# A change to a kernel

A Trainium2 kernel in raw Bass. Each change is traced through the code before it is run; then its result is given, and at the end why.

## The inputs

From the reference program:

~~~python
D_MODEL = 1024
BATCH = 1
SEQ = 256
DEPTH = 2
N_MEM = 256
EPS = 1e-6
NEG_INF = -1e30
HEAD_DIM = 64
ROPE_DIM = HEAD_DIM // 4
ROPE_THETA = 500000.0
A_HEADS = 8
A_WIDTH = A_HEADS * HEAD_DIM
MOBA_BLOCK = 256
MOBA_TOPK = 3
MOBA_QCHUNK = 32
B_GROUPS = 8
B_WIDTH = B_GROUPS * HEAD_DIM
GMLP_CHUNK = 128
GLA_HEADS = 4
GLA_DK = (D_MODEL // 2) // GLA_HEADS
GLA_DV = D_MODEL // GLA_HEADS
GLA_LOWRANK = 16
GLA_TAU = 16.0
GLA_CHUNK = 64
X_HEADS = 4
X_HEAD_DIM = D_MODEL // X_HEADS
D_FF = -(-8 * D_MODEL // (3 * 256)) * 256
EV_IN = 3 * A_WIDTH + 2 * B_WIDTH
OD_IN = 2 * GLA_HEADS * GLA_DK + 2 * GLA_HEADS * GLA_DV
GRID_W = 64
CTX_LEN = 256
N_MIXERS = 3
N_HEADS = 16
N_KV_HEADS = 4
HEAD_DIM_2 = D_MODEL // N_HEADS
Q_PER_KV = N_HEADS // N_KV_HEADS
QKV_DIM = (N_HEADS + 2 * N_KV_HEADS) * HEAD_DIM_2
ATTN_SCALE = HEAD_DIM_2 ** -0.5
ROPE_THETA_2 = 10000.0
BLOCK_Q = 128
WINDOW = 128
NA_WIN_H = 8
NA_WIN_W = 16
N_GROUPS = 4
EXPERTS_PER_GROUP = 8
TOP_K_IN_GROUP = 2
def setup_inputs(seed=0):
    out = dict(first_inputs(seed))
    for name, value in second_inputs(seed + 1).items():
        if name != "x":
            out[name + "_2"] = value
    return out
def setup_inputs(seed=0):
    import zlib
    import numpy as np
    out = dict(_drawn_inputs(seed))
    spreads = {}
    factors = {'norm_mem_q': 6.74,
     'norm_mem_kv': 5.951,
     'ev_q_gain': 8.0,
     'ev_k_gain': 8.0,
     'ev_b_s': 3.166,
     'ev_ln_g': 4.764,
     'ev_ln_b': 8.0,
     'od_b_g': 8.0,
     'od_o_gain': 3.105,
     'xa_q_gain': 5.734,
     'xa_k_gain': 6.839,
     'b_ada_2': 2.804,
     'g_attn_2': 8.0,
     'sink_a_2': 8.0,
     'gq_b_2': 8.0,
     'gk_b_2': 8.0,
     'b_group_2': 21.111,
     'b_router_2': 7.339}
    for name, (base, spread) in spreads.items():
        noise = np.random.default_rng([zlib.crc32(name.encode()), seed]).standard_normal(out[name].shape)
        drawn = base * np.exp(spread * noise) if base else spread * noise
        out[name] = jnp.asarray(drawn.astype(out[name].dtype))
    for name, factor in factors.items():
        out[name] = (out[name] * factor).astype(out[name].dtype)
    return out
~~~

## The kernel

This version passes the check below. Parts that the changes do not touch are left out, as marked.

~~~python
from contextlib import ExitStack
import numpy as np
import concourse.bass as bass
from concourse import mybir
F32 = mybir.dt.float32
F32R = mybir.dt.float32r
I32 = mybir.dt.int32
U32 = mybir.dt.uint32
ALU = mybir.AluOpType
ACT = mybir.ActivationFunctionType
AX = mybir.AxisListType.X
P = 128
D = 1024
KD = D // P
# ... lines 15 to 24 left out
GL_HEADS, GL_DK, GL_DV, GL_CHUNK, GL_TAU = 4, 128, 256, 64, 16.0
# ... lines 26 to 32 left out
N_EXP, N_GRP, EXP_H = 32, 4, 512
ROWS = 64
CAP = 512
EMPTY = 4096
MODW = 6 * D
C_IDENT, C_POW, C_FIRST = 0, P, P + 32
C_TRIL, C_CHUNK, C_SAME, C_BEFORE, C_ONES = (C_FIRST + P * i for i in range(5))
C_WIN0 = C_FIRST + 5 * P
# ... lines 41 to 49 left out
C_ALL = C_ROW + ROWS
def shape_constants():
# ... lines 52 to 73 left out
    for t in range(2):
        tok = P * t + i
# ... lines 76 to 83 left out
class Tally:
    def __init__(self):
        self.made, self.seen, self.latest = {}, {}, None
    def up(self, sem, by=1):
        self.made[id(sem)] = self.made.get(id(sem), 0) + by
        self.latest = (sem, self.made[id(sem)])
        return sem, by
    def last(self):
# ... lines 92 to 94 left out
    def next(self, sem, n=1):
        self.seen[id(sem)] = self.seen.get(id(sem), 0) + n
        return sem, self.seen[id(sem)]
def build_program(nc, I, out):
    with ExitStack() as ctx:
        def sb(name, shape, dt=F32):
            return ctx.enter_context(nc.sbuf_tensor("sb_" + name, shape, dt))
        def sem(name):
            return ctx.enter_context(nc.semaphore(name))
        psum = ctx.enter_context(nc.psum_tensor("bank", [P, 8, NB], F32))
        bank = [psum[:, b, :] for b in range(8)]
        T0, T1, S0, S1 = 4, 5, 6, 7
# ... lines 107 to 113 left out
        def rnd(ap):
            return bass.AP(rounded[ap.tensor.name], ap.offset, ap.ap)
        def whole(ap):
            return rnd(ap).bitcast(F32)
        xs = sb("xs", [P, 4, D])
        bc = sb("bc", [P, 3, D])
        cst = sb("cst", [P, C_ALL])
        st = sb("st", [P, 256])
# ... lines 122 to 134 stand in the diff
        DR = {"raw": nc.dram_tensor("scratch_raw", [2, 2, MODW], F32, kind="Internal").ap(),
              "mod": nc.dram_tensor("scratch_mod", [2, 2, MODW], F32, kind="Internal").ap(),
              "tok": nc.dram_tensor("scratch_tokens", [512, D], F32, kind="Internal").ap(),
              "w": nc.dram_tensor("scratch_w", [512], F32, kind="Internal").ap(),
              "y": [nc.dram_tensor(f"scratch_y{l}", [1024, D], F32, kind="Internal").ap() for l in range(2)]}
        s = {n: sem(n) for n in (
            "act_back", "act_go", "act_step", "ctx_loaded", "bcx", "o_split", "dve_step", "e_ready",
            "es_ready", "fin_ready", "first_loaded", "first_half", "gla_dve", "h_ready", "idx_ready", "x1_loaded", "logits_read", "rows_zeroed", "in_loaded",
            "marks_ready", "fix_loaded", "mem_loaded", "mod_stored", "raw_stored0", "raw_stored1", "silu_ready", "ms_ready", "mul_ready", "nmax_ready", "out_done",
            "pool_step", "passed", "prep_ready", "proj_act", "steps_ready", "rstd_ready", "sil_ready",
            "small_l", "small_loaded", "stat_ready", "stat_rstd", "w_used", "x_loaded",
            "y_loaded0", "y_loaded1", "y_loaded2", "y_loaded3", "y_scaled", "y_stored", "weights_ready", "weights_stored", "weights_loaded", "y_zeroed", "own_rows", "own_w", "own_full", "w_hi", "w_lo", "x_hi", "p_ready", "bc0", "bc1", "bc2", "tok_stored0", "tok_stored1",
        )}
        landed = [sem(f"landed{i}") for i in range(LAND)]
# ... lines 149 to 155 stand in the diff
            return {n: sem(f"moe{l}_{n}") for n in names}
        moe = [loop_sems(l) for l in range(2)]
        stream = []
        first = {}
        def dense(name, w, rows, cols, order=None):
            first[name] = len(stream)
            kr = rows // P
# ... lines 163 to 204 left out
        for n in range(len(stream)):
            rows = [("ada", k) for k in modulated_before.get(n, ())]
# ... lines 207 to 230 left out
        def since(engine, signal, n):
            if not (isinstance(n, int) and n <= 0):
                engine.wait_ge(signal, n)
        def steps_less_2(engine):
            return engine.value_load(steps_i[0:1, 0:1], min_val=N_EXP // 2 - 2, max_val=CAP // ROWS * (N_EXP // 2) - 2)
        def expert_steps(engine, v, body, first=True):
# ... lines 237 to 268 left out
        def view(at, *dims):
            n = int(np.prod(dims))
            v = A[:, at:at + n]
            if len(dims) == 1:
                return v
            names = "abcde"[:len(dims)]
            return v.rearrange(f"p ({' '.join(names)}) -> p {' '.join(names)}", **dict(zip(names, dims)))
# ... lines 276 to 300 left out
        R = KV_HEADS // 2
# ... lines 302 to 323 left out
        def row_stats(l, g, kind, heads):
            at = 64 + 8 * kind + 4 * (g % 2) if l == 0 else 12 + 4 * kind + 2 * (g % 2)
            return st[:, at:at + heads]
# ... lines 327 to 335 left out
        LO_QKV0 = ((view(10240, KD, 2 * P), 0), (hT, 0))
        def low(lo, t, k0=0, k1=KD):
            v, off = lo[t // 2] if isinstance(lo[0], tuple) else lo
# ... lines 339 to 345 stand in the diff
                     view(2 * EXP_H, EXP_H).unsqueeze(1).to_broadcast([P, 2, EXP_H]))]
        place_marks = view(1536, 2, 2, 2, ROWS)
        placed = view(3 * D, D)
        places = st[:, 72:80].rearrange("p (q s) -> p q s", s=2)
# ... lines 350 to 356 left out
        monehot = view(9648, 4, 2, N_EXP)
        mtmp = view(10032, 4, 4 * N_EXP)
        m_before, m_ones = view(10544, P), view(10672, P)
        BLK = CAP // ROWS
        mcols = [view(2 * D, 8, BLK, N_EXP), view(8192, 4, BLK, N_EXP)]
        mrow = view(11264, 8, ROWS)
        mpast = view(11776, 8, BLK + 1)
        mval = view(11848, 8, BLK)
        own_row = st[0:ROWS, 56:58]
        own_y = view(8192, 2, 2, D)
        OWN_BANKS = (((T0, T1), (S0, S1)), ((T0, T1), (0, 1)))
# ... lines 368 to 381 left out
        STAT, RSTD = (104, 176, 192, 208), (124, 64, 200, 216)
# ... lines 383 to 422 left out
        def _(sp):
            c = Tally()
            sp.dma_start(xs[:, 0, :], I["x"][0, 0:P, :]).then_inc(s["x_loaded"], 16)
            sp.dma_start(cst[:, 0:C_FIRST], I["shape_constants"][:, 0:C_FIRST]).then_inc(s["first_loaded"], 16)
            def behind_first_weights():
                sp.dma_start(xs[:, 1, :], I["x"][0, P:2 * P, :]).then_inc(s["x1_loaded"], 16)
                sp.dma_start(cst[:, C_FIRST:], I["shape_constants"][:, C_FIRST:C_ALL]).then_inc(s["in_loaded"], 16)
                with nc.allow_non_contiguous_dma(reason="features of the condition rows by partition"):
                    for q, v in enumerate((I["c_2"][0], I["c_ctx_2"])):
                        sp.dma_start(cond[:, :, q], v.rearrange("(k p) -> p k", p=P)).then_inc(s["in_loaded"], 16)
                    sp.dma_start(posi[:], I["positions"][0].rearrange("(t p) -> p t", p=P)).then_inc(s["in_loaded"], 16)
            def load(p):
                what, n = loads[p]
                if holder[p]:
                    sp.wait_ge(s["w_used"], turn[holder[p]] + 1)
                full = ring[slot_at[p]][:]
                if what == "ada":
                    dst = full.rearrange("p (k n) -> p k n", k=KD)
                    for k0 in (0, KD // 2):
                        sp.dma_start(dst[:, k0:k0 + KD // 2, :], ada[n][:, k0:k0 + KD // 2, :]).then_inc(landed[slot_at[p]], 16)
# ... lines 443 to 445 left out
                if cols == "gu":
                    dst = full.rearrange("p (k two n) -> p k two n", k=KD, two=2)
                    for half in range(2):
                        sp.dma_start(dst[:, :, half, :], src[:, :, half, :]).then_inc(landed[slot_at[p]], 16)
                elif cols == "pair":
                    for a in range(2):
                        sp.dma_start(dst[a * HD:(a + 1) * HD, :, :], src[a]).then_inc(landed[slot_at[p]], 16)
                elif p == 0:
                    sp.dma_start(dst[:, 0:KD // 2, :], src[:, 0:KD // 2, :]).then_inc(s["first_half"], 16)
                    for k0 in (KD // 2, KD // 2 + 2):
                        sp.dma_start(dst[:, k0:k0 + 2, :], src[:, k0:k0 + 2, :]).then_inc(landed[slot_at[p]], 16)
                else:
                    for k0, k1 in halves(n):
                        sp.dma_start(dst[:, k0:k1, :], src[:, k0:k1, :]).then_inc(landed[slot_at[p]], 16)
            def experts(l):
                m = moe[l]
                w3 = I["w_gate_2"][l], I["w_up_2"][l], I["w_down_2"][l]
                def fetch(part, h, e):
# ... lines 464 to 466 left out
                    sp.dma_start(dst, src).then_inc(m[f"landed{3 * h + part}"], 16)
# ... lines 468 to 471 left out
                def pair(i, last):
                    for j in range(2):
                        e = i * 2 + j
                        if not (last and j == 1):
                            sp.wait_ge(m["pe_hidden"], e)
                            gate_and_up(1 - j, e + 1)
                        sp.wait_ge(m["pe_y_hi"], e - 1)
# ... lines 479 to 483 left out
                for used, slots in ((turn["w", n0] + 1, idle), (turn["w", n0 + 1] + 1, behind), (uses_to[l], None)):
                    sp.wait_ge(s["w_used"], used)
# ... lines 486 to 489 left out
                sp.wait_ge(s["logits_read"], l + 1)
                if l == 0:
                    fetch(0, 2, 2)
                sp.wait_ge(s["steps_ready"], l + 1)
# ... lines 494 to 500 stand in the diff
                if l == 1:
                    for row, of_down in zip(down_rows(2), range(4)):
                        sp.dma_start(row, w3[2][2].rearrange("(p k) n -> p k n", p=P)[:, of_down, :]).then_inc(m["landed8"], 16)
                sp.wait_ge(m["pe_hidden"], 1)
                gate_and_up(1, 3)
                sp.wait_ge(m["pe_hidden"], 2)
                gate_and_up(0, 4)
                if l == 0:
                    sp.wait_ge(m["pe_y_hi"], 1)
                    fetch(2, 0, 2)
                    sp.wait_ge(m["pe_y_hi"], 2)
                else:
                    sp.wait_ge(m["pe_y_hi"], 1)
                fetch(2, 1, 3)
                expert_steps(sp, less_2, pair, first=False)
                def rows(t):
                    sp.dma_start(rows_of(t), DR["y"][l][2 * t * P:2 * (t + 1) * P, :].rearrange("(p j) d -> p j d", j=2)).then_inc(s[f"y_loaded{t}"], 16)
                sp.wait_ge(s["y_stored"], 1 + 2 * l)
                rows(0)
                if l == 0:
                    sp.wait_ge(m["pe_hidden"], steps * 2 - 1)
                    load(loads_to[0])
                rows(1)
                if l == 0:
                    load(loads_to[0] + 1)
                    sp.wait_ge(s["y_stored"], 2)
                    sp.wait_ge(s["own_w"], OWN_READY)
                    rows(2)
                    rows(3)
            at = 0
            for l in range(2):
                for p in range(at, loads_to[l]):
                    if p == (loads_to[0] // 2, loads_to[0] + 2)[l]:
                        for q in range(4):
                            sp.dma_start(DR["y"][l][q * P:(q + 1) * P, :], I["shape_constants"][:, C_ALL + 512:]).then_inc(s["y_zeroed"], 16)
                    if p == LAND:
                        sp.dma_start(xs[:, 2:4, :], I["mem"][0].rearrange("(t p) d -> p t d", p=P)).then_inc(s["mem_loaded"], 16)
# ... lines 538 to 540 left out
                at = loads_to[l] + 2
                experts(l)
            for t in range(2):
                sp.wait_ge(*c.next(s["fin_ready"]))
                sp.dma_start(out[0, t * P:(t + 1) * P, :], hb[:, t, :]).then_inc(s["out_done"], 16)
            sp.wait_ge(s["out_done"], 32)
        @block.tensor
        def _(pe):
# ... lines 549 to 702 left out
            def pair_attention(l):
# ... lines 704 to 709 left out
                for g in range(n + 3):
                    if g < n:
# ... lines 712 to 714 left out
                        for part in range(2):
                            i = pairs[part % len(pairs)]
                            kind = 0 if t < 2 and part == 0 else 1
# ... lines 718 to 1021 left out
            def route(l, tiles):
# ... lines 1023 to 1056 left out
                claim(S1)
                for q in range(2 * tiles):
                    if q % tiles == 0:
                        pe.wait_ge(*c.next(s["marks_ready"]))
                    ins = pe.matmul(bank[S1][0:ROWS, 0:BLK * N_EXP], rnd(mrow[:, q, :]), rnd(mcols[l][:, q, :, :]), start=q == 0, stop=q == 2 * tiles - 1)
                publish(ins, S1, "d")
            def place_rows(i):
                m = moe[1]
                pe.wait_ge(m["marked"], i + 1)
                pe.sem_inc(s["passed"], 1)
                for half in range(2):
# ... lines 1068 to 1070 left out
                    ins.then_inc(m["pe_xT"], 1)
            def turn_placed(i):
                m = moe[1]
                pe.wait_ge(m["xT"], i * 4 + 2)
                pe.sem_inc(s["passed"], 1)
                for k in range(KD):
                    ins = pe.transpose(bank[T0 + k // 4][:, k % 4 * P:(k % 4 + 1) * P], placed[:, k:D:KD], ident)
                    if k % 4 == 3:
                        ins.then_inc(m["pe_xT"], 1)
# ... lines 1080 to 1091 stand in the diff
                less_2 = steps_less_2(pe)
                steps = less_2 + 2
                for b in range(8):
                    if l == 0 or b not in (T0, T1):
                        claim(b)
                def hidden(j, h, k0, k1):
                    for k in range(k0, k1):
                        for part in range(2):
                            w = moe_home(h, part).rearrange("p (k n) -> p k n", k=KD)
                            ins = pe.matmul(bank[2 * j + part][part * ROWS:(part + 1) * ROWS, :], mxT[:, j, k, :], w[:, k, :],
# ... lines 1102 to 1104 left out
                def turn_act(j, e):
                    pe.wait_ge(m["acted"], e + 1)
                    pe.sem_inc(s["passed"], 1)
                    for k in range(4):
                        ins = pe.transpose(bank[2 * j][:, k * ROWS:(k + 1) * ROWS], mact[0:ROWS, j, k:EXP_H:4], ident[0:ROWS, 0:ROWS])
                    ins.then_inc(m["pe_aT"], 1)
                def down(j, e, h, landed_down):
# ... lines 1112 to 1114 left out
                    for part in ("lo", "hi"):
                        since(pe, m[f"y_{part}"], e)
# ... lines 1117 to 1120 left out
                            if k == 3:
                                ins.then_inc(m[f"pe_y_{part}"], 1)
                def pair(i, last):
                    for j in range(2):
# ... lines 1125 to 1139 stand in the diff
                            down(1 - j, e - 1, *down_home(l, i if j else i - 1, 1 - j))
                def own_products(steps):
                    w = own_tables(l)[3]
                    for t in range(2):
                        for j in range(2):
                            if t == 0:
                                pe.wait_ge(s["own_w"], OWN_READY + j + 1 if l else 3 + j)
                            for half, part in ((1, "hi"), (0, "lo")):
                                if t == 1 - l and (l or j == 0):
                                    pe.wait_ge(m[f"y_{part}"], steps * 2 - 1 + j if l else steps * 2)
                                ins = pe.matmul(bank[OWN_BANKS[l][t][half]], w[:, j, t * P:(t + 1) * P], own_rows_of(l, j)[:, half * NB:(half + 1) * NB],
# ... lines 1151 to 1157 stand in the diff
                own_products(steps)
                pe.wait_ge(m["y_lo"], steps * 2)
                pe.wait_ge(m["y_hi"], steps * 2)
            even_mixer()
# ... lines 1162 to 1171 left out
        def _(act):
# ... lines 1173 to 1175 left out
            def release(ins, b):
                ins.then_inc(*c.up(free["a"][b]))
# ... lines 1178 to 1182 left out
            def flag(sem_):
                act.wait_ge(*c.last())
                act.activation(st[:, 60:61], cst[:, 0:1], ACT.Copy).then_inc(*c.up(sem_))
            def high(b, dst, n=4):
                take(b)
                act.activation(rnd(dst), bank[b][:, 0:n * P].rearrange("p (k n) -> p k n", k=n), ACT.Copy).then_inc(*c.up(s["x_hi"]))
# ... lines 1189 to 1192 left out
            def split_first(part):
                act.wait_ge(*((s["first_half"], 16) if part == 0 else (landed[slot_at[0]], 32)))
                k0, k1 = halves(0)[part]
                act.activation(rnd(high_of(0)[:, k0:k1, :]), slot_of(0)[:, k0:k1, :], ACT.Copy).then_inc(*c.up(s["w_hi"]))
            def split(n):
# ... lines 1198 to 1201 left out
                for k0, k1 in halves(n):
                    act.activation(rnd(high_of(n)[:, k0:k1, :]), slot_of(n)[:, k0:k1, :], ACT.Copy).then_inc(*c.up(s["w_hi"]))
# ... lines 1204 to 1227 left out
            def modulated_block(n, b):
# ... lines 1229 to 1233 left out
                act.wait_ge(*c.last())
# ... lines 1235 to 1265 left out
            def project(i, t, b):
                take(b)
                *parts, (dst, src) = projected(i, t, b)
                for to, of in parts:
                    act.activation(to, of, ACT.Copy).then_inc(*c.up(s["act_step"]))
                release(act.activation(dst, src, ACT.Copy), b)
            def pair_attention(l):
                steps = pair_steps(l)
                n = len(steps)
                for g in range(n + 4):
# ... lines 1276 to 1281 left out
                    if g < n:
# ... lines 1283 to 1286 left out
                        for h in range(heads):
                            a, at = h // len(pairs), h % len(pairs) * nk
# ... lines 1289 to 1390 left out
            def linear_attention():
# ... lines 1392 to 1402 left out
                act.wait_ge(*c.last())
# ... lines 1404 to 1412 left out
                for t in range(2):
                    cs, ends = GL_CS[t], GL_DEC[t]
                    take(cs)
                    act.activation(gl_b[:, t, :], bank[cs][:, :], ACT.Copy).then_inc(*c.up(s["act_back"]))
# ... lines 1417 to 1419 left out
                    act.wait_ge(*c.last())
# ... lines 1421 to 1436 left out
                for n in range(2 * GL_HEADS):
                    take(n % 4)
                    at = STAT[n // GL_HEADS] + n % GL_HEADS
                    act.activation(hb[:, n % 2, n // 2 % 4 * GL_DV:(n // 2 % 4 + 1) * GL_DV], bank[n % 4][:, 0:GL_DV], ACT.Square,
                                   accum_out=st[:, at:at + 1]).then_inc(*c.up(s["act_back"]))
# ... lines 1442 to 1489 left out
            def route(l, tiles):
                def stored(t):
                    act.wait_ge(*c.next(s["h_ready"]))
                    if l == 0:
                        act.dma_start(DR["tok"][t * P:(t + 1) * P, :], hr[:, t, :]).then_inc(s[f"tok_stored{t % 2}"], 16)
# ... lines 1495 to 1497 left out
                def turned(t):
                    for half, b in enumerate((T0, T1)):
                        copy_out(b, hT[:, 4 * half:4 * half + 4, t * P:(t + 1) * P], bank[b].rearrange("p (k n) -> p k n", k=4))
                        if t == tiles - 2 and half == 0:
                            act.activation(rnd(view(10544, 2 * P)), cst[:, C_BEFORE:C_BEFORE + 2 * P], ACT.Copy).then_inc(*c.up(s["act_step"]))
                            act.wait_ge(*c.last())
# ... lines 1504 to 1515 left out
                    turned(3)
                else:
                    turned(0)
# ... lines 1519 to 1526 stand in the diff
                        act.wait_ge(*c.next(s["act_go"]))
# ... lines 1528 to 1543 stand in the diff
                    since(act, m["my_free"], e - 1)
                    act.activation(my[0:ROWS, j, 0:NB], bank[S0][0:ROWS, :], ACT.Copy).then_inc(m["y_lo"], 1)
                def y_both(j, e):
                    act.wait_ge(m["pe_y_lo"], e + 1)
                    since(act, m["my_free"], e - 1)
                    act.activation(my[0:ROWS, j, 0:NB], bank[S0][0:ROWS, :], ACT.Copy).then_inc(m["y_lo"], 1)
                    act.wait_ge(m["pe_y_hi"], e + 1)
                    act.activation(my[0:ROWS, j, NB:2 * NB], bank[S1][ROWS:P, :], ACT.Copy).then_inc(m["y_hi"], 1)
# ... lines 1552 to 1563 stand in the diff
                            y_both(0, e - 1)
                        elif l == 0 and not (opening(i) and j == 0):
                            y_lo(1 - j, e - 1)
                        if isinstance(i, int) and i == 1 and j == 1:
# ... lines 1568 to 1570 left out
                            act.dma_start(own_wide, DR["w"].partition_broadcast(ROWS)).then_inc(s["weights_loaded"], 16)
                            act.dma_start(own_count, I["shape_constants"][0:ROWS, C_ALL:C_ALL + 512]).then_inc(s["weights_loaded"], 16)
                if l == 1:
                    rows_out(0)
                    placed_turned(0)
                act.wait_ge(*c.next(s["steps_ready"]))
                less_2 = steps_less_2(act)
                act.wait_ge(s["weights_ready"], l + 1)
                if l == 1:
                    act.wait_ge(s["weights_loaded"], 32)
# ... lines 1581 to 1587 stand in the diff
                    y_both(1, less_2 * 2 + 3)
                    split(moe_at[0])
                for t in range(2):
                    if l == 0 and t == 1:
# ... lines 1592 to 1595 left out
            def scale_rows(tiles):
                for t in tiles:
                    act.wait_ge(*c.next(s[f"y_loaded{t}"], 16))
                    act.activation(rows_of(t)[:, 0, :], rows_of(t)[:, 0, :], ACT.Copy, scale=mwt[:, 2 * t:2 * t + 1]).then_inc(*c.up(s["y_scaled"]))
# ... lines 1600 to 1610 left out
        def _(dve):
            c = Tally()
            def step(ins):
                ins.then_inc(*c.up(s["dve_step"]))
                dve.wait_ge(*c.last())
            def settle():
                dve.wait_ge(*c.last())
            def take(b):
                dve.wait_ge(*c.next(full["d"][b]))
            def release(ins, b):
                ins.then_inc(*c.up(free["d"][b]))
            def flag(sem_):
                step(dve.tensor_copy(st[:, 61:62], cst[:, 0:1]))
                dve.tensor_copy(st[:, 62:63], cst[:, 0:1]).then_inc(*c.up(sem_))
# ... lines 1625 to 1811 left out
            def pair_attention(l, quarters):
                steps = pair_steps(l)
                n = len(steps)
                for g in range(n + 4):
                    if g < n:
# ... lines 1817 to 1821 left out
                        if window(l, t):
                            at, mask = window(l, t)
# ... lines 1824 to 2046 left out
            def linear_attention():
# ... lines 2048 to 2083 left out
                def gated(t):
                    dve.wait_ge(*c.next(s["stat_rstd"]))
                    for h in range(GL_HEADS):
                        at = slice(h * GL_DV, (h + 1) * GL_DV)
# ... lines 2088 to 2142 left out
            def joint(l):
# ... lines 2144 to 2162 left out
                def query_tables():
# ... lines 2164 to 2166 left out
                    dve.tensor_tensor(q_cos, both(C_COS), gain.unsqueeze(1).to_broadcast([P, 2, HD]), ALU.mult).then_inc(*c.up(s["dve_step"]))
# ... lines 2168 to 2257 left out
                dve.tensor_copy(st[:, 63:64], cst[:, 0:1]).then_inc(*c.up(s["o_split"]))
# ... lines 2259 to 2268 left out
                for t in tiles:
                    residual(None, [(1, t)], gates=(2, 0), u0=u0 + len(tiles) + t)
                    step(dve.tensor_copy(st[:, 63:64], cst[:, 0:1]))
                    dve.tensor_copy(st[:, 63:64], cst[:, 0:1]).then_inc(*c.up(s["act_go"]))
# ... lines 2273 to 2284 left out
            def mark(i):
                m = moe[1]
                if not (isinstance(i, int) and i == 0):
                    dve.wait_ge(m["marked"], i)
                    dve.tensor_scalar(places, places, -2.0 * ROWS, None, ALU.add).then_inc(m["places"], 1)
                    dve.wait_ge(m["places"], i)
                    dve.wait_ge(m["pe_xT"], i * 4 - 2)
                row = cst[:, C_ROW:C_ROW + ROWS].unsqueeze(1).to_broadcast([P, 8, ROWS])
                at = places.rearrange("p q s -> p (q s)").unsqueeze(2).to_broadcast([P, 8, ROWS])
                dve.tensor_tensor(place_marks.rearrange("p t j s n -> p (t j s) n"), row, at, ALU.is_equal).then_inc(m["equals"], 1)
                dve.wait_ge(m["equals"], i + 1)
                dve.tensor_tensor(place_marks[:, :, 0, :, :], place_marks[:, :, 0, :, :], place_marks[:, :, 1, :, :], ALU.add).then_inc(m["marked"], 1)
            def route(l, tiles):
# ... lines 2298 to 2300 left out
                def choose(t0, t1):
# ... lines 2302 to 2309 left out
                    if t1 == T:
                        dve.sem_inc(s["logits_read"], 1)
# ... lines 2312 to 2341 left out
                dve.tensor_tensor(rnd(mtmp[:, 0:T, 0:N_EXP]), hot[:, :, 0, :], hot[:, :, 1, :], ALU.add).then_inc(*c.up(s["marks_ready"]))
# ... lines 2343 to 2349 left out
                wide = lambda v, n: v.unsqueeze(2).to_broadcast([P, J, n])
# ... lines 2351 to 2353 left out
                step(dve.tensor_tensor(past, wide(blocks, BLK + 1), cst[:, C_IOTA:C_IOTA + BLK + 1].unsqueeze(1).to_broadcast([P, J, BLK + 1]), ALU.is_ge))
                step(dve.tensor_reduce(whole_blocks, past, AX, ALU.add))
                if l == 1:
                    step(dve.tensor_scalar(places[:, :, 1], mtmp[:, 3, 64:68], float(ROWS), -float(ROWS * N_EXP), ALU.mult, ALU.add))
                    step(dve.tensor_tensor(places[:, :, 1], places[:, :, 1], rank, ALU.add))
                    step(dve.scalar_tensor_tensor(places[:, :, 0], whole_blocks, float(ROWS * (N_EXP - 1)), places[:, :, 1], ALU.mult, ALU.add))
                    step(dve.tensor_scalar(places[:, :, 1], places[:, :, 0], -float(ROWS), None, ALU.add))
                    mark(0)
                step(dve.scalar_tensor_tensor(whole_blocks, whole_blocks, -float(ROWS), rank, ALU.mult, ALU.add))
                step(dve.tensor_tensor(rnd(mrow[:, 0:J, :]), cst[:, C_ROW:C_ROW + ROWS].unsqueeze(1).to_broadcast([P, J, ROWS]), wide(whole_blocks, ROWS), ALU.is_equal))
                step(dve.tensor_tensor(value, past[:, :, 0:BLK], past[:, :, 1:BLK + 1], ALU.subtract))
                step(dve.tensor_tensor(value, value, wide(cst[:, C_ASG:C_ASG + J], BLK), ALU.mult))
                hots = monehot[:, 0:T, :, :].rearrange("p t j e -> p (t j) e")
                for half in range(2):
                    q = slice(half * T, (half + 1) * T)
# ... lines 2369 to 2377 stand in the diff
                settle()
                step(dve.tensor_scalar(n, most, float(ROWS), 1.0, ALU.is_gt, ALU.add))
                for k in range(2, T * P // ROWS):
                    step(dve.scalar_tensor_tensor(n, most, float(k * ROWS), n, ALU.is_gt, ALU.add))
                dve.tensor_scalar(steps_i[:], n, float(N_EXP // 2), -2.0, ALU.mult, ALU.add).then_inc(*c.up(s["steps_ready"]))
# ... lines 2383 to 2393 left out
                dve.sem_inc(s["weights_ready"], 1)
            def experts(l):
# ... lines 2396 to 2402 left out
                def y_hi(j, e):
                    dve.wait_ge(m["pe_y_hi"], e + 1)
                    since(dve, m["my_free"], e - 1)
                    if l == 0:
                        dve.tensor_copy(my[0:ROWS, j, NB:2 * NB], bank[S1][ROWS:P, :]).then_inc(m["y_hi"], 1)
                        return
                    dve.tensor_tensor(my[0:ROWS, j, NB:2 * NB], bank[S1][ROWS:P, :], bc[ROWS:P, 2, NB:2 * NB], ALU.mult).then_inc(m["y_hi"], 1)
# ... lines 2410 to 2421 left out
                        dve.tensor_copy(mup[0:ROWS, j, :], bank[2 * j + 1][ROWS:P, :]).then_inc(m["up"], 1)
# ... lines 2423 to 2439 left out
                def gated_own(j, e):
                    to = own_rows_of(0, j)
                    for half, part in enumerate(("lo", "hi")):
                        dve.wait_ge(m[f"y_{part}"], e + 1)
                        at = slice(half * NB, (half + 1) * NB)
# ... lines 2445 to 2459 left out
                added = lambda: dve.tensor_copy(st[:, 62:63], cst[:, 0:1]).then_inc(*c.up(s["act_go"]))
# ... lines 2461 to 2528 left out
        def experts(pool, c, step, l):
            m = moe[l]
            tiles = 4 - 2 * l
# ... lines 2532 to 2563 stand in the diff
                own = last and l == 1
                if last:
# ... lines 2566 to 2573 stand in the diff
                    if l == 0 and last and j == 1:
                        pool.sem_inc(s["y_stored"], 1)
                        for t in range(2):
                            pool.wait_ge(s[f"y_loaded{t}"], 16)
# ... lines 2578 to 2585 stand in the diff
            steps = less_2 + 2
            expert_steps(pool, less_2, pair)
            if l == 0:
                pool.wait_ge(m["acted"], steps * 2)
                pool.sem_inc(s["passed"], 1)
# ... lines 2591 to 2594 left out
            pool.sem_inc(s["y_stored"], 1)
        @block.gpsimd
        def _(pool):
            c = Tally()
            def step(ins):
                ins.then_inc(*c.up(s["pool_step"]))
                pool.wait_ge(*c.last())
            def fill(slot, *rows):
                at = 0
                for row in rows:
                    n = row.shape[-1]
                    pool.dma_start(bc[:, slot, at:at + n], row.partition_broadcast(P)).then_inc(s[f"bc{slot}"], 16)
                    at += n
            def norms(n=2):
                for i in range(n):
                    pool.wait_ge(*c.next(s["ms_ready"]))
                    pool.tensor_tensor(st[:, 8 + i:9 + i], st[:, 4 + i:5 + i], cst[:, C_POW:C_POW + 1], ALU.pow).then_inc(*c.up(s["rstd_ready"]))
            def normed(n=2):
                pool.wait_ge(*c.next(s["h_ready"], n))
            def stats(*groups, places=None):
                for i, g in enumerate(groups):
                    q = places[i] if places else 0
                    pool.wait_ge(*c.next(s["stat_ready"]))
                    pool.tensor_tensor(st[:, RSTD[q]:RSTD[q] + g], st[:, STAT[q]:STAT[q] + g], cst[:, C_POW:C_POW + g], ALU.pow).then_inc(*c.up(s["stat_rstd"]))
            def mod(l, which, k):
                return dr_mod[l, which, k * D:(k + 1) * D]
            def modulation(l):
                step(pool.memset(mod_g, 1.0))
                step(pool.memset(mod_one, 0.0))
                for q in range(2):
                    pool.dma_start(mod_b[48 * q:48 * q + 48, :], I["b_ada_2"][l].rearrange("(m c) -> m c", c=P)).then_inc(s["fix_loaded"], 16)
                    for name, k in (("g_attn_2", 1), ("g_ffn_2", 4)):
                        at = 48 * q + 8 * k
                        pool.dma_start(mod_g[at:at + 8, :], I[name][l].rearrange("(m c) -> m c", c=P)).then_inc(s["fix_loaded"], 16)
                        pool.dma_start(mod_one[at:at + 8, :], I["shape_constants"][0:8, C_ONES:C_ONES + P]).then_inc(s["fix_loaded"], 16)
                for q in range(2):
                    pool.wait_ge(s[f"raw_stored{q}"], 32 * 6 * (l + 1))
                pool.dma_start(mod_v, DR["raw"][l].rearrange("q (m c) -> (q m) c", c=P)).then_inc(s["fix_loaded"], 16)
# ... lines 2633 to 2681 left out
            for l in range(2):
# ... lines 2683 to 2717 left out
                if l == 0:
                    pool.wait_ge(s["rows_zeroed"], 1)
# ... lines 2720 to 2744 left out
~~~

## The check

Each version is built for the chip and then run in the instruction-level simulator with its race detector on. The run must end, and the outputs must be finite and agree with the reference within bounds. A version can fail by a data race, a semaphore race, a deadlock, NaN or inf, wrong values, a read of memory that it has not written, or a refusal by the build. The simulator fills memory that was never written with NaN and refuses most reads of bytes that still belong to an earlier tile. The race detector takes semaphore waits and drains, with what follows from them, as order. Queue order serves between TensorE's matmuls and transposes, except in the row-tile case below; on another engine it does not order a compute instruction's write after an earlier compute instruction's read, whatever the distance. It also counts as data races, when nothing orders them, two engines on one PSUM bank and 32-partition quadrant, reads included; two matmuls from different row tiles of one tiling mode into one bank and quadrant; and two Pool instructions in which different Q7 cores both read or both write the same 16 partitions, the cores being counted from each operand's start partition. A wait on an engine's compute instruction covers its earlier compute instructions. Most reads of SBUF or PSUM bytes last written under another tensor's name are refused, padding included.

## Change 1, to the kernel above

~~~diff
--- before.py
+++ after.py
@@ -122,13 +122,13 @@
         ropec = sb("ropec", [P, 2, 2, 8])
         posi = sb("posi", [P, 2], I32)
         spare = sb("spare", [P, NB])
-        idx = spare[0:ROWS, :].bitcast(U32).rearrange("p (a b) -> p a b", a=2)
+        idx = spare[:, :].bitcast(U32).rearrange("p (a b) -> p a b", a=2)
         silu_s = sb("silu", [P, KD, 32])
         fix = sb("fix", [P, 2, P])
         mod_raw = spare[:, 0:2 * P].rearrange("p (b c) -> p b c", b=2)
         mod_v, mod_b = spare[0:96, 2 * P:3 * P], spare[0:96, 3 * P:4 * P]
         mod_g, mod_one = fix[0:96, 0, :], fix[0:96, 1, :]
-        pick = sb("pick", [ROWS, 2, 2], U32)
+        pick = sb("pick", [P, 2, 2], U32)
         steps_i = sb("steps_i", [P, 1], I32)
         ident = cst[:, C_IDENT:C_IDENT + P]
         hTf = hT[:].rearrange("p a b -> p (a b)")
@@ -149,7 +149,7 @@
         readers = [("a", b) for b in (0, 1, 2, 3, T0, T1, S0, S1)] + [("d", b) for b in range(8)]
         full, free = ({r: {b: sem(f"{what}_{r}{b}") for q, b in readers if q == r} for r in "ad"} for what in ("full", "free"))
         def loop_sems(l):
-            by_rows = ["places", "equals", "marked"] if l else ["rows0", "rows1", "picked_in"]
+            by_rows = ["places", "equals", "marked"] if l else ["rows", "picked_in"]
             names = ["landed%d" % q for q in range(SLOTS + 2 + l)] + by_rows + [
                 "stored0", "stored1", "pe_hidden", "pe_xT", "pe_aT", "pe_y_lo", "pe_y_hi",
                 "xT", "silu", "up", "acted", "aT", "y_lo", "y_hi", "my_free", "picked_out"]
@@ -339,7 +339,7 @@
             if len(v.shape) == 4:
                 return v[:, t // 2, k0:k1, t % 2 * P:(t % 2 + 1) * P]
             return v[:, k0:min(k1, v.shape[1]), (off + t) * P:(off + t + 1) * P]
-        mx = view(0, 2, D)
+        mx = view(0, D)
         mxT = view(2048, 2, KD, ROWS)
         act_home = [(view(4096, 2, EXP_H), view(5120, 2, EXP_H // P, ROWS), view(3072, 2, EXP_H)),
                     (view(0, EXP_H).unsqueeze(1).to_broadcast([P, 2, EXP_H]), view(EXP_H, 2, EXP_H // P, ROWS),
@@ -494,7 +494,7 @@
                 less_2 = steps_less_2(sp)
                 steps = less_2 + 2
                 if l == 0:
-                    sp.wait_ge(m["rows0"], 16)
+                    sp.wait_ge(m["rows"], 16)
                 else:
                     fetch(0, 2, 2)
                 fetch(1, 2, 2)
@@ -1080,12 +1080,13 @@
             def experts(l):
                 m = moe[l]
                 mact, mactT = act_home[l][0:2]
-                def turn_rows(j, e, landed_rows):
-                    pe.wait_ge(m[f"rows{j}"], landed_rows * 16)
+                def turn_gathered(i):
+                    pe.wait_ge(m["rows"], (i + 1) * 16)
                     pe.sem_inc(s["passed"], 1)
                     for k in range(KD):
-                        ins = pe.transpose(bank[T0 + j][:, k * ROWS:(k + 1) * ROWS], mx[0:ROWS, j, k:D:KD], ident[0:ROWS, 0:ROWS])
-                    ins.then_inc(m["pe_xT"], 1)
+                        ins = pe.transpose(bank[T0 + k // 4][:, k % 4 * P:(k % 4 + 1) * P], mx[:, k:D:KD], ident)
+                        if k % 4 == 3:
+                            ins.then_inc(m["pe_xT"], 1)
                 if l == 1:
                     turn_placed(0)
                 pe.wait_ge(*c.next(s["steps_ready"]))
@@ -1125,15 +1126,15 @@
                         e = i * 2 + j
                         before = not (opening(i) and j == 0)
                         h = home(i, j)
-                        pe.wait_ge(m["xT"], i * 4 + 4 if l else e + 1)
+                        pe.wait_ge(m["xT"], i * 4 + 4 if l else i * 2 + 2)
                         for part in range(2):
                             pe.wait_ge(m[f"landed{3 * h + part}"], landing(i, j) * 16)
                         hidden(j, h, 0, KD // 2)
                         if before:
                             turn_act(1 - j, e - 1)
                         hidden(j, h, KD // 2, KD)
-                        if l == 0 and not (last and j == 1):
-                            turn_rows(1 - j, e + 1, i + 1 + j)
+                        if l == 0 and j == 1 and not last:
+                            turn_gathered(i + 1)
                         if l == 1 and not last:
                             (place_rows, turn_placed)[j](i + 1)
                         if before:
@@ -1151,7 +1152,7 @@
                                                 start=j == 0, stop=j == 1)
                         ins.then_inc(s["own_full"], 1)
                 if l == 0:
-                    turn_rows(0, 0, 1)
+                    turn_gathered(0)
                 expert_steps(pe, less_2, pair)
                 turn_act(1, less_2 * 2 + 3)
                 down(1, less_2 * 2 + 3, 1, steps)
@@ -1519,8 +1520,8 @@
                     stored(1)
                     turned(1)
                 if l == 0:
-                    zeros = cst[:, C_WIN0:C_WIN0 + P].unsqueeze(1).to_broadcast([P, 2 * KD, P])
-                    act.activation(view(0, 2 * KD, P), zeros, ACT.Copy).then_inc(s["rows_zeroed"], 1)
+                    zeros = cst[:, C_WIN0:C_WIN0 + P].unsqueeze(1).to_broadcast([P, KD, P])
+                    act.activation(view(0, KD, P), zeros, ACT.Copy).then_inc(s["rows_zeroed"], 1)
                 for t in range(0, tiles, tiles // 2):
                     n = tiles // 2
                     for v in (st[:, 32 + 4 * t:32 + 4 * (t + n)], st[:, 48 + t:48 + t + n]):
@@ -1528,16 +1529,13 @@
                         act.activation(v, v, ACT.Exp).then_inc(*c.up(s["act_back"]))
             def experts(l):
                 m = moe[l]
-                def turned_rows(j, e):
-                    act.wait_ge(m["pe_xT"], e + 1)
-                    act.activation(mxT[:, j, :, :], bank[T0 + j][:, :].rearrange("p (k n) -> p k n", k=KD), ACT.Copy).then_inc(m["xT"], 1)
                 def rows_out(i):
                     for half in range(2):
                         act.wait_ge(m["pe_xT"], i * 4 + half + 1)
                         act.activation(placed[:, half * NB:(half + 1) * NB], bank[T0 + half], ACT.Copy).then_inc(m["xT"], 1)
                 def placed_turned(i):
                     for half in range(2):
-                        act.wait_ge(m["pe_xT"], i * 4 + half + 3)
+                        act.wait_ge(m["pe_xT"], i * 4 + half + 3 if l else i * 2 + half + 1)
                         act.activation(mxT[:, :, 4 * half:4 * half + 4, :], bank[T0 + half].rearrange("p (k j n) -> p j k n", k=4, j=2), ACT.Copy).then_inc(m["xT"], 1)
                 def y_lo(j, e):
                     act.wait_ge(m["pe_y_lo"], e + 1)
@@ -1552,12 +1550,11 @@
                 def pair(i, last):
                     for j in range(2):
                         e = i * 2 + j
-                        more = not (last and j == 1)
                         act.wait_ge(m["pe_hidden"], e + 1)
                         since(act, m["acted"], e - 1)
                         act.activation(msil[0:ROWS, j, :], bank[2 * j][0:ROWS, :], ACT.Silu).then_inc(m["silu"], 1)
-                        if l == 0 and more:
-                            turned_rows(1 - j, e + 1)
+                        if l == 0 and j == 1 and not last:
+                            placed_turned(i + 1)
                         if l == 1 and not last:
                             (rows_out, placed_turned)[j](i + 1)
                         if l == 0 and last and j == 1:
@@ -1581,7 +1578,7 @@
                 with nc.allow_non_contiguous_dma(reason="routing weights by token"):
                     act.dma_start(DR["w"].rearrange("(t p j) -> p t j", p=P, j=2), mwt[:, 0:4].rearrange("p (t j) -> p t j", j=2)).then_inc(s["weights_stored"], 16)
                 if l == 0:
-                    turned_rows(0, 0)
+                    placed_turned(0)
                 expert_steps(act, less_2, pair)
                 if l == 0:
                     scale_rows([0])
@@ -2369,9 +2366,10 @@
                     dve.tensor_tensor(rnd(mcols[l][:, q, :, :]), value[:, q, :].unsqueeze(3).to_broadcast([P, T, BLK, N_EXP]),
                                       hots[:, q, :].unsqueeze(2).to_broadcast([P, T, BLK, N_EXP]), ALU.mult).then_inc(*c.up(s["marks_ready"]))
                 take(S1)
-                release(dve.tensor_scalar(idx[:, 0, :], bank[S1][0:ROWS, 0:BLK * N_EXP], float(EMPTY), None, ALU.add), S1)
+                release(dve.tensor_scalar(idx[0:ROWS, 0, :], bank[S1][0:ROWS, 0:BLK * N_EXP], float(EMPTY), None, ALU.add), S1)
                 settle()
-                dve.tensor_scalar(idx[:, 1, :], idx[:, 0, :], 1, None, ALU.logical_shift_right).then_inc(*c.up(s["idx_ready"]))
+                for half in range(2 - l):
+                    dve.tensor_scalar(idx[half * ROWS:(half + 1) * ROWS, 1, :], idx[0:ROWS, 0, :], 1, None, ALU.logical_shift_right).then_inc(*c.up(s["idx_ready"]))
                 settle()
                 most, n = st[:, 0:1], st[:, 1:2]
                 release(dve.tensor_reduce(most, bank[S0][:, T * N_EXP:(T + 1) * N_EXP], AX, ALU.max), S0)
@@ -2532,32 +2530,29 @@
             if l == 0:
                 for q in range(2):
                     pool.wait_ge(*c.next(s[f"tok_stored{q}"], 16 * tiles // 2))
-            pool.wait_ge(*c.next(s["idx_ready"]))
+            pool.wait_ge(*c.next(s["idx_ready"], 2 - l))
             def apart():
                 pool.sem_inc(s["passed"], 1)
-            def column(kind, e):
-                return idx[:, kind, e:e + 1] if isinstance(e, int) else idx[:, kind, bass.ds(e, 1)]
-            def gather(j, e):
-                since(pool, m["pe_xT"], e - 1)
+            def column(kind, e, half=0):
+                of_half = idx[half * ROWS:(half + 1) * ROWS, kind, :]
+                return of_half[:, e:e + 1] if isinstance(e, int) else of_half[:, bass.ds(e, 1)]
+            def gather(i):
+                since(pool, m["pe_xT"], i * 2)
                 apart()
-                if isinstance(e, int):
-                    pool.sem_inc(m["picked_in"], 1)
-                    at = column(1, e)
-                else:
-                    pool.tensor_copy(pick[:, 0, j:j + 1], column(1, e)).then_inc(m["picked_in"], 1)
-                    pool.wait_ge(m["picked_in"], e + 1)
-                    apart()
-                    at = pick[:, 0, j:j + 1]
-                pool.indirect_dma_start(out=mx[0:ROWS, j, :], out_offset=None, in_=DR["tok"],
-                                        in_offset=bass.IndirectOffsetOnAxis(ap=at, axis=0),
-                                        bounds_check=tiles * P - 1, oob_is_err=False).then_inc(m[f"rows{j}"], 16)
+                for half in range(2):
+                    pool.tensor_copy(pick[half * ROWS:(half + 1) * ROWS, 0, 0:1], column(1, i * 2 + half, half)).then_inc(m["picked_in"], 1)
+                pool.wait_ge(m["picked_in"], i * 2 + 2)
+                apart()
+                pool.indirect_dma_start(out=mx, out_offset=None, in_=DR["tok"],
+                                        in_offset=bass.IndirectOffsetOnAxis(ap=pick[:, 0, 0:1], axis=0),
+                                        bounds_check=tiles * P - 1, oob_is_err=False).then_inc(m["rows"], 16)
             def store(j, e):
-                pool.tensor_copy(pick[:, 1, j:j + 1], column(0, e)).then_inc(m["picked_out"], 1)
+                pool.tensor_copy(pick[0:ROWS, 1, j:j + 1], column(0, e)).then_inc(m["picked_out"], 1)
                 pool.wait_ge(m["picked_out"], e + 1)
                 pool.wait_ge(m["y_lo"], e + 1)
                 pool.wait_ge(m["y_hi"], e + 1)
                 apart()
-                pool.indirect_dma_start(out=DR["y"][l], out_offset=bass.IndirectOffsetOnAxis(ap=pick[:, 1, j:j + 1], axis=0),
+                pool.indirect_dma_start(out=DR["y"][l], out_offset=bass.IndirectOffsetOnAxis(ap=pick[0:ROWS, 1, j:j + 1], axis=0),
                                         in_=my[0:ROWS, j, :], in_offset=None,
                                         bounds_check=2 * tiles * P - 1, oob_is_err=False).then_inc(m[f"stored{j}"], 16)
             def pair(i, last):
@@ -2566,8 +2561,8 @@
                     for j in range(2):
                         pool.tensor_copy(own_row[:, j:j + 1], column(0, i * 2 + j)).then_inc(s["own_rows"], 1)
                 for j in range(2):
-                    if l == 0 and not last:
-                        gather(j, i * 2 + j + 2)
+                    if l == 0 and j == 0 and not last:
+                        gather(i + 1)
                     if not opening(i):
                         pool.wait_ge(m[f"stored{j}"], i * 16)
                         pool.sem_inc(m["my_free"], 1)
@@ -2578,8 +2573,7 @@
                     if not (opening(i) and j == 0) and not (own and j == 1):
                         store(1 - j, i * 2 + j - 1)
             if l == 0:
-                gather(0, 0)
-                gather(1, 1)
+                gather(0)
             pool.wait_ge(s["y_zeroed"], 64 * (l + 1))
             pool.wait_ge(*c.next(s["steps_ready"]))
             less_2 = steps_less_2(pool)
~~~

### Trace

1. The hunks, in order.
 - `idx` becomes a U32 view [128, 2, 256] of all of `spare`; `pick` becomes [128, 2, 2].
 - Layer 0 semaphores: `rows0`, `rows1` become one `rows`.
 - `mx` goes from `view(0, 2, D)` to `view(0, D)`, A columns 0..1023.
 - SP waits on `rows` for 16.
 - PE: `turn_rows` becomes `turn_gathered(i)`, 128x128 transposes into T0 (k 0..3) and T1 (k 4..7), two `pe_xT` increments per pair; the `xT` threshold becomes 2i+2.
 - ACT zeroes 1024 columns; `turned_rows` gives way to `placed_turned` with a layer 0 threshold; `more` goes.
 - DVE writes `idx[.., 1, :]` once per half in layer 0, raising `idx_ready` twice.
 - Pool: one 128-row gather per pair through `pick[:, 0, 0:1]`, issued at j == 0.

2. Index table. DVE writes `idx[0:ROWS, 0, :]` from bank S1, then `settle()`. Half 0 writes partitions 0..63 of columns 256..511, and half 1 writes 64..127 of the same columns. Both read `idx[0:64, 0, :]`, already waited for, and their outputs are disjoint. The half 1 operation has one input starting at partition 0 and its output at 64. `mup[0:ROWS]` from `bank[..][ROWS:P, :]` is the same kind of shift, in the other direction. A single-input instruction is never the two-SBUF-input case that can hang under the VectorE page of the Trainium skill. Sizes: BLK * N_EXP = 8 * 32 = 256, which is the b dimension.

3. `idx_ready`. Layer 0 gives 2, and layer 1 gives one more, 3. Pool waits `c.next(..., 2 - l)`: 2, then 3. The second increment also covers the earlier DVE instruction. The following `settle()` waits for the same latest count. The counts agree.

4. Does new use of `spare` partitions 64..127 meet `mod_b` or `mod_v` (0..95, columns 256..511)? Those tables already shared columns and partitions 0..63 with the old `idx[:, 1, :]`. `mod_v` is one DMA over all 96 partitions, so an order for its lower rows orders its upper rows. `mod_b` for q = 1 covers 48..95 and already touched the old rows. Pool's reads of half 1 end at `wait_ge(m["picked_in"], i * 2 + 2)`, before anything later on Pool. Other users of `spare` are in left-out lines; nothing printed uses only the upper half.

5. Gather 0. `since(pool, pe_xT, 0)` makes no wait. Copies write `pick[0:64, 0, 0]` from `idx[0:64, 1, 0]` and `pick[64:128, 0, 0]` from `idx[64:128, 1, 1]`. `picked_in` reaches 2, the wait is for 2, then the DMA reads all 128 offsets. Every offset byte is written under `pick`. An empty entry is 4096 >> 1 = 2048, above the bound 511, so its row is skipped and keeps the zeros from ACT. The zero write has KD * P = 1024 columns, exactly `mx`, over 128 partitions, and Pool waits for `rows_zeroed`.

6. Q7 cores. Counted from the start partition, the half 1 copy uses cores 0..3 on partitions 64..127, where a 128-partition Pool operation uses cores 4..7. Could such a neighbour be unordered? Earlier `norms`/`stats` operations signal `rstd_ready`/`stat_rstd`, results from which the tokens and later the indices are made; Pool then waits `idx_ready`. Later operations stand behind the `picked_in` wait. The two copies touch different partitions. `store` copies and `own_row` copies lie in 0..63, with cores 0..3 again. If the gather's own offset read counts as core work, the next copy follows it through `rows` and `pe_xT`. This closes on waits.

7. Reuse of `mx` and `pick`. Gather 1 waits `pe_xT` >= 2, and `turn_gathered(0)` gives 1 at k = 3 and 2 at k = 7, after waiting `rows` >= 16. So gather 0 has landed and both transposed halves are read. A middle trip, i = 5: gather 6 waits 12; turns 0..5 give 12. In the last pair no gather and no turn is issued. Two DMAs therefore never share `rows` in flight, which is the hazard the DMA page of the Trainium skill warns of. `turn_gathered(6)` waits 7 * 16, matching gathers 0..6. SP's wait for 16 can only be passed by gather 0 having landed, since gather 1 depends on that.

8. Banks T0/T1. In layer 0 all eight banks are claimed before `turn_gathered(0)`. `turn_gathered(i+1)` stands in pair i after PE waited `xT` >= 2i+2, which is both ACT copies of pair i, so the old contents have been read. Hidden products use banks 0..3 and outputs S0/S1. `own_products` enters T0/T1 after the last pair, whose `xT` wait covers the last ACT reads. Full 128-row transposes share no bank with the 64-row `turn_act`, which is in 0 or 2.

9. Layout. Bank column k%4 * 128 + j * 64 + n holds row n of expert j. ACT reads it as `"p (k j n) -> p j k n"` with k=4, j=2, giving `mxT[:, j, 4*half + k, n]`. Feature p*8 + k matches the old `k:D:KD` slice. Values are right. Thresholds: i*2+1 and i*2+2, as PE raises them.

10. `mxT` overwrite. ACT writes both j halves in pair i, j == 1, after waiting `pe_hidden` >= 2i+2, so both hidden products of pair i are done. At the start `mxT[:, 1]` (2560..3071) is now written before the loop, earlier than before. `mcols[0]` is `view(2048, 8, 8, 32)`, 2048..4095. Its PE reads precede `publish(ins, S1, "d")`, then `idx_ready`, the gather, PE's turn and `pe_xT` >= 1. This orders the earlier write as well.

11. Deadlock? Pair i: Pool gather i+1 needs turn i, done by PE in pair i-1. PE turn i+1 needs that gather, issued after Pool's `store(0, 2i-2)` of pair i-1. That store needs `y_lo`/`y_hi` of 2i-2, from PE's `down(0, 2i-2)` and ACT's `y_lo` in pair i-1, j == 1. ACT there first runs `placed_turned(i)`, which needs only turn i. `my_free` is 2i-2 after Pool's pair i-1, enough for output 2i-1. Every edge points to an earlier trip or to an earlier point of the same trip. The old j == 0 gather waited on a turn at this same PE place, and the removed j == 1 gather takes its waits with it.

12. Bounds and legality. For i+1 at most 127, e is at most 255 in a 256-column row. `rows` peaks at 128 * 16 = 2048, as did `rows0`. The indirect DMA is on Pool, as the Trainium skill requires. No printed ACT line still names `more`. The semaphore list is shorter. `pick` already reserved its bytes on every partition.

13. Weighing. No fault was met. The riskiest accesses are the early write of `mxT[:, 1]` over `mcols[0]`, closed by `pe_xT` following `idx_ready`, and the half 1 copy on other cores, closed by the `idx_ready` and `picked_in` waits. Doubt remains only for users of `spare` and of A's upper partitions in left-out lines. The forecast is a pass.

Verdict before the run: it passes the check (chance of passing: 83 in 100).

### Result

The version failed with a data race.

~~~text
RaceCondition: Serialization hazard (Pool instruction with Q7 core 4 reading SBUF partitions 64-79 then Pool instruction with Q7 core 0 reading SBUF partitions 64-79): the earlier instruction completes at semaphore $211 >= 16 and engine Pool has only waited for $211 >= 0 when the current instruction issues; two Q7 cores both reading, or both writing, the same 16 SBUF partitions at the same time can corrupt data and hang the Pool engine (seen on trn2 hardware). Make the Pool engine wait for the earlier instruction's completion before it issues the current one.
Earlier instruction:
I-14146 :  PL DMACopy out=[dt.float32@scratch_y0_set:[[1024, 1024], [1, 1024]]] in=[dt.float32@sb_arena_set+6144:[[12288, 64], [1, 1024]], dt.uint32@sb_pick_set+2:[[4, 64], [1, 1]], R[Pool_val_1023_14144]] queue=qPoolDynamic mode=Copy oob_is_err=False cce_op=AluOpType.bypass single_packet=False ant_dge_precooked=False  update:S[moe0_stored0]+=16
Current instruction:
I-14150 :  PL TensorCopy out=[dt.uint32@sb_pick_set+256:[[4, 64], [1, 1]]] in=[dt.uint32@sb_spare_set+33029:[[512, 64], [1, 1]]]  update:S[moe0_picked_in]++1
~~~

## Trying a fix

The message counts the scatter from `my` and `pick[0:ROWS, 1, 0:1]` as core 4 reading partitions 64-79; semaphore $211 is `stored0`. The later copy reads `sb_spare` element 33029 = 64 * 512 + 256 + 5: half 1, column 5, so `gather(2)` in pair 1. Its operand starts at partition 64, making core 0 read 64-79. `store(0, 0)` was issued in pair 0, and `wait_ge(m["stored0"], 16)` follows the gather. Step 6 closed the gather's own DMA but left out the scatter. The half 1 copy set this off; scatters through `stored1` meet it too. The repair needs one copy from partition 0, so core 4 serves 64-79. Shifting the upper table one column left allows that; waiting for both scatters first would cost their overlap with the gather.

~~~diff
--- before.py
+++ after.py
@@ -2370,5 +2370,5 @@
                 settle()
                 for half in range(2 - l):
-                    dve.tensor_scalar(idx[half * ROWS:(half + 1) * ROWS, 1, :], idx[0:ROWS, 0, :], 1, None, ALU.logical_shift_right).then_inc(*c.up(s["idx_ready"]))
+                    dve.tensor_scalar(idx[half * ROWS:(half + 1) * ROWS, 1, 0:BLK * N_EXP - half], idx[0:ROWS, 0, half:BLK * N_EXP], 1, None, ALU.logical_shift_right).then_inc(*c.up(s["idx_ready"]))
                 settle()
                 most, n = st[:, 0:1], st[:, 1:2]
@@ -2534,13 +2534,11 @@
             def apart():
                 pool.sem_inc(s["passed"], 1)
-            def column(kind, e, half=0):
-                of_half = idx[half * ROWS:(half + 1) * ROWS, kind, :]
-                return of_half[:, e:e + 1] if isinstance(e, int) else of_half[:, bass.ds(e, 1)]
+            def column(kind, e, rows=ROWS):
+                return idx[0:rows, kind, e:e + 1] if isinstance(e, int) else idx[0:rows, kind, bass.ds(e, 1)]
             def gather(i):
                 since(pool, m["pe_xT"], i * 2)
                 apart()
-                for half in range(2):
-                    pool.tensor_copy(pick[half * ROWS:(half + 1) * ROWS, 0, 0:1], column(1, i * 2 + half, half)).then_inc(m["picked_in"], 1)
-                pool.wait_ge(m["picked_in"], i * 2 + 2)
+                pool.tensor_copy(pick[:, 0, 0:1], column(1, i * 2, P)).then_inc(m["picked_in"], 1)
+                pool.wait_ge(m["picked_in"], i + 1)
                 apart()
                 pool.indirect_dma_start(out=mx, out_offset=None, in_=DR["tok"],
~~~

Every Pool compute operand in the gather now starts at partition 0, so core 4 keeps partitions 64-79 beside a scatter in flight. Column 2i holds expert 2i below and 2i + 1 above. The upper half leaves column 255 unwritten, but the last even column is 254. `picked_in` rises once per pair, matching its wait; `idx_ready` still rises twice. The remaining risk is another fault hidden behind this one, in lines left out. Chance of passing: 85 in 100.

The patched version passed the check.

The run confirms that with a single copy starting at partition 0 the reported core pair is gone and no later fault shows; the patched version was not run on a chip. The patch cures the fault by aligning the cores, adds no wait, and keeps the 128-row gather beside a scatter in flight. It gives up only the upper half's unused column 255. The try was wrong that scatters through `stored1` meet the fault too. `store(1, 2i - 1)` is issued in pair i after `gather(i + 1)`, and the wait for `stored1` at j == 1 of that pair covers it before the next gather. Only the `stored0` scatter is in flight there, so waiting first would have meant one scatter, not both.

## Why change 1 failed

The rule is the checker's: two Q7 cores may not both read, or both write, the same 16 partitions unordered, cores being counted from each operand's start. Before the change each `pick` copy started at partition 0, so a partition kept its core even beside a scatter in flight. Why the scatter counts beyond its 64 printed rows is not printed; likely all cores count for an indirect DMA. The hazard is real on trn2, so a chip is exposed if the scatter reads as reported.

The trace in hindsight. Step 6 went wrong. It found the right mismatch, "the half 1 copy uses cores 0..3 on partitions 64..127", but listed only compute operations and the gather's own DMA as neighbours, and passed over the store's `indirect_dma_start`. It allowed that the gather's offset read might count as core work, but did not ask the same of the scatter. "Later operations stand behind the `picked_in` wait" is true only of what follows one gather. It does not order the next gather's copies after a store.

The printed order in `pair` shows the gap: `gather(i + 1)` comes first, then the `stored{j}` wait, while the previous pair ended with a store. Only the scatter's reach past partition 63 needed the checker's own rule.

Step 13 ranked this copy among the riskiest, but closed it with `idx_ready` and `picked_in`, neither of which the scatter raises.

To carry over. When a Pool operand gets a new start partition, pair its instruction with every Pool instruction that can be in flight beside it, indirect DMAs included even when their operands seem to cover other partitions. Where different cores would both read, or both write, the same 16 partitions, align the start partitions or have Pool wait, directly or through what follows from it, for the earlier instruction's completion.
